# A change to a kernel

A Trainium2 kernel in Tile for eight cores. Each change is traced through the code before it is run; then its result is given, and at the end why.

## The inputs

From the reference program:

~~~python
D_MODEL = 1024
BATCH = 1
SEQ = 512
DEPTH = 1
GRID_W = 64
CTX_LEN = 256
HEAD_DIM = 64
A_HEADS = 4
A_KV_HEADS = 2
A_WIDTH = A_HEADS * HEAD_DIM
A_KV_WIDTH = A_KV_HEADS * HEAD_DIM
HY_WIDTH = 256
HY_ORDER = 2
HY_IN = (HY_ORDER + 1) * HY_WIDTH
HY_BANDS = 16
HY_EMB_DIM = 1 + 2 * HY_BANDS
HY_HIDDEN = 64
HY_FILTER_CH = 2 * HY_ORDER * HY_WIDTH
HY_FAST_DECAY = 0.3
HY_SLOW_DECAY = 1.5
HY_TARGET = 1e-2
D_HEADS = 4
D_VALUE_DIM = 2 * HEAD_DIM
D_WIDTH = D_HEADS * D_VALUE_DIM
D_QK_WIDTH = D_HEADS * 2 * HEAD_DIM
MIX_WIDTH = A_WIDTH + HY_WIDTH + D_WIDTH
IN_SPLITS = (A_WIDTH, A_WIDTH + A_KV_WIDTH, A_WIDTH + 2 * A_KV_WIDTH, A_WIDTH + 2 * A_KV_WIDTH + HY_IN, A_WIDTH + 2 * A_KV_WIDTH + HY_IN + D_QK_WIDTH, A_WIDTH + 2 * A_KV_WIDTH + HY_IN + 2 * D_QK_WIDTH)
IN_WIDTH = A_WIDTH + 2 * A_KV_WIDTH + HY_IN + 2 * D_QK_WIDTH + D_WIDTH
D_FF = 2816
ROPE_THETA = 10000.0
Q_BLOCK = 128
EPS = 1e-6
kernel_name = 'hybrid_parallel_heads_flow_block'
~~~

## The kernel

This version passes the check below. Parts that the changes do not touch are left out, as marked.

~~~python
import math
import ml_dtypes
import numpy as np
import concourse.bass as bass
from concourse import mybir
F32 = mybir.dt.float32
F32R = mybir.dt.float32r
BF16 = mybir.dt.bfloat16
ACT = mybir.ActivationFunctionType
ALU = mybir.AluOpType
AX = mybir.AxisListType
EPS = 1e-6
# ... lines 13 to 25 left out
def _tables():
    t = np.arange(512)
    inv = 10000.0 ** (-np.arange(16, dtype=np.float32) / 16)
    ang = np.concatenate([(t // 64)[:, None] * inv, (t % 64)[:, None] * inv], -1).astype(np.float32)
    rope = np.zeros((128, 2, 72), np.float32)
    for p in range(128):
        f = (p % 64) // 2
        if f < 16:
            rope[p, 0, 0:8], rope[p, 1, 0:8] = np.cos(ang)[::64, f], np.sin(ang)[::64, f]
        else:
            rope[p, 0, 8:], rope[p, 1, 8:] = np.cos(ang)[:64, f], np.sin(ang)[:64, f]
    om = 2 * math.pi * (np.arange(512) + 0.5) / 1024
    th = om[:, None] * (t + 0.5)[None, :]
    dft = np.stack([np.cos(th), np.sin(th)], 1).astype(ml_dtypes.bfloat16)
    ph = (om / 2).reshape(4, 128).T
    rot = np.stack([np.cos(ph), np.sin(ph)], 1).astype(np.float32)
    tt = (t / 511.0).astype(np.float32)
    w = (2.0 * math.pi * t / 512).astype(np.float32)
    bands = np.linspace(1e-4, 15, 16).astype(np.float32)
    z = np.concatenate([tt[None], np.cos(bands[:, None] * w), -np.sin(bands[:, None] * w)], 0).astype(np.float32)
    dl = np.linspace(math.log(1e-2) / 1.5, math.log(1e-2) / 0.3, 256).astype(np.float32)
    decay = np.exp(-tt[:, None] * np.abs(dl)[None]).astype(np.float32)
    ident = np.eye(128, dtype=np.float32)
    L = np.zeros((128, 128), np.float32)
    for i in range(64):
        L[2 * i + 1, 2 * i] = -1.0
        L[2 * i, 2 * i + 1] = 1.0
    bo = np.zeros((128, 128), np.float32)
    bo[:64, :64] = 1
    bo[64:, 64:] = 1
    msk = np.zeros((128, 3, 128), np.float32)
# ... lines 57 to 73 stand in the diff
    kvh = pid // 4
    V, S, G, T, Q = nc.vector, nc.scalar, nc.gpsimd, nc.tensor, nc.sync
    with (
        tc.sbuf_pool(name="sb", bufs=1) as sb,
# ... lines 78 to 83 stand in the diff
        def tl(name, shape, dt=F32, on=None, at=0):
            size = int(np.prod(shape[1:])) * (2 if dt == BF16 else 4)
            size = (size + 31) // 32 * 32
            if on is None:
                off = top[0]
                top[0] += size
                REG[name] = (off, size)
            else:
                off = REG[on][0] + at
                assert at + size <= REG[on][1], (name, on, at, size, REG[on])
# ... lines 94 to 100 stand in the diff
        def psb(shape=(128, 512), dt=F32):
# ... lines 102 to 107 stand in the diff
        S.dma_start(out=v1[0:8, :], in_=ins["c"][0].rearrange("(k p) -> k p", p=128))
        S.dma_start(out=v1[8:16, :], in_=ins["c_ctx"][:].rearrange("(k p) -> k p", p=128))
# ... lines 110 to 117 stand in the diff
        win = ins["w_in"][0]
# ... lines 119 to 165 stand in the diff
        V.tensor_copy(onesr[:], onesf[:])
        m4f = tl("m4f", [96, 4], F32)
        V.memset(m4f[:], 0.0)
        V.memset(m4f[0:64, 0:2], 1.0)
# ... lines 170 to 196 stand in the diff
        V.tensor_tensor(sl[:], v1T[:, 0:16], sg[:], op=ALU.mult)
        s4v = s4[:].rearrange("p k (v h) -> p v k h", v=2)
        slv = sl[:].rearrange("p (v k) -> p v k", v=2)
        V.tensor_copy(s4v[:, :, :, 0], slv)
        V.tensor_tensor(s4v[:, :, :, 1], slv, s4v[:, :, :, 0], op=ALU.subtract)
        V.tensor_copy(mine[:, 0:768].rearrange("p (k j) -> p k j", k=8), pxt[:])
        pA = psb([128, 2, 4])
        for b in range(2):
            for k in range(8):
                mm(pA[:, b, :], wmA[:, k, b * 128:(b + 1) * 128], s4[:, k, :], k == 0, k == 7)
        mA = tl("mA", [128, 2, 2])
        V.tensor_reduce(mA[:], pA[:].rearrange("p b (v h) -> p b v h", v=2), axis=AX.X, op=ALU.add)
        V.tensor_tensor(mA[:], mA[:], v1T[:, 24:26].unsqueeze(2).to_broadcast([128, 2, 2]), op=ALU.add)
        EA = tl("EA", [128, 8, 4])
# ... lines 211 to 218 stand in the diff
        lw(96, 128, head * 128 + 1280)
        lw(480, 64, kvh * 64 + 384)
# ... lines 221 to 247 stand in the diff
            Q.dma_start(out=woX[64 + 32 * h:96 + 32 * h, h], in_=wout[256:512, :].rearrange("(k p) n -> p k n", p=32))
        wmB = tl("wmB", [128, 8, 4, 128], BF16)
        for j in range(4):
            Q.dma_start(out=wmB[:, :, j, :], in_=wmod[:, bass.ds(pid * 128 + (2048 + 1024 * j), 128)].rearrange("(k p) n -> p k n", p=128))
# ... lines 252 to 286 stand in the diff
        V.scalar_tensor_tensor(am[:], scv, 1.0, v1T[:, 16:24].unsqueeze(2).to_broadcast([128, 8, 2]), op0=ALU.add, op1=ALU.mult)
        sh4 = tl("sh4", [128, 8, 2, 2], BF16)
        V.tensor_copy(sh4[:, :, :, 0], shv)
        V.tensor_tensor(sh4[:, :, :, 1], shv, sh4[:, :, :, 0], op=ALU.subtract)
        WH = tl("WH", [128, 8, 672], BF16)
        WL = tl("WL", [128, 8, 384], BF16)
        CH = tl("CH", [128, 8, 448], BF16)
# ... lines 294 to 376 stand in the diff
            mm(pss[:, 0:nl], bones[:], sq[:, 0:nl], True, False)
            mm(pss[:, 0:nl], onesr[0:4, :], rel, False, True)
# ... lines 379 to 384 stand in the diff
            t1 = tmp("f512", [128, 512])
            G.tensor_tensor(t1[:, 0:nl], k0f[:, 0:nl], gc, op=ALU.mult)
            t2 = tmp("f512", [128, 512])
            V.tensor_tensor(t2[:, 0:nl], psx[:, 0:nl], sn, op=ALU.mult)
# ... lines 389 to 424 stand in the diff
        V.tensor_reduce(hn[:], pn[:].rearrange("p (t d o) -> p o t d", t=4, d=2), axis=AX.XY, op=ALU.add)
# ... lines 426 to 510 stand in the diff
        S.activation(le[:], ls[:], ACT.Exp)
# ... lines 512 to 530 stand in the diff
                    for f in range(4):
                        mm(q[:, t, :], dft[:, f, a, t * 128:(t + 1) * 128], y[:, a, f, :], a == 0 and f == 0, a == 1 and f == 3)
            V.tensor_tensor(dst, q[:], gate, op=ALU.mult)
        def scores(q, k):
            p = psw()
            mm(p[:, 0:512], q, k[:, 0:512])
            mm(p[:, 512:768], q, k[:, 512:768])
            ng = tmp("ng", [128, 1], bufs=4)
            V.tensor_reduce(ng[:], p[:, 0:768], axis=AX.X, op=ALU.max, negate=True)
            pr = tmp("pr", [128, 768], BF16)
            rsum = tmp("rsum", [128, 1], bufs=4)
            S.activation(pr[:], p[:, 0:768], ACT.Exp, bias=ng[:], accum_out=rsum[:])
            return pr, rsum
        def values(pr, rsum, vcols, nv):
            pt = psb([128, 6, 128], BF16)
# ... lines 546 to 562 left out
        def out_a(t, pr, rsum):
# ... lines 564 to 566 left out
            jk = tmp("jka", [128, 64])
# ... lines 568 to 574 left out
        def out_d1(t, od, pr, rsum):
            po1, rc1 = values(pr, rsum, 64, 128)
            c1 = tmp("c1", [128, 1])
            V.tensor_tensor(c1[:], rc1[:], nlam[:], op=ALU.mult)
            V.scalar_tensor_tensor(od[:], po1[:, 0:128], c1[:], od[:], op0=ALU.mult, op1=ALU.add)
            jk = tmp("jkd", [128, 128])
# ... lines 581 to 620 left out
        EX = tl("EX", [128, 8, 6])
# ... lines 622 to 627 left out
        for t in range(4):
            r0 = 64 + 32 * (t // 2)
            c0 = 256 + 128 * (t % 2)
            T.transpose(pY[r0:r0 + 32, c0:c0 + 128], yhb[:, t, :], ident, tile_position=(0, r0))
        V.tensor_copy(yT[:], pY[:])
        with tc.collective(replica_groups=GROUPS, shared_outs=[EX[:], EY[:]], sems=2) as cc:
            s1, s2 = cc.sems
            i1 = cc.remote_dma_broadcast_einops(EX[:], sx[:], remote_sem=s1, repeat="R p f -> S p R f")
            i2 = cc.remote_dma_broadcast_einops(EY[:], yT[:], remote_sem=s2, repeat="R p f -> S p R f")
            cc.wait_inc(s1, i1, acquire=[EX[:]])
            cc.wait_inc(s2, i2, acquire=[EY[:]])
# ... lines 639 to 670 left out
        xg = tl("xg", [128, 513], BF16, on="WL", at=0)
# ... lines 672 to 678 left out
        ES = tl("ES", [128, 8, 4])
        EH = tl("EH", [128, 8, 513], BF16, on="WH", at=0)
        with tc.collective(replica_groups=GROUPS, shared_outs=[ES[:], EH[:]], sems=2) as cc:
            s1, s2 = cc.sems
            i1 = cc.remote_dma_broadcast_einops(ES[:], s2t[:], remote_sem=s1, repeat="R p f -> S p R f")
            i2 = cc.remote_dma_broadcast_einops(EH[:], xg[:], remote_sem=s2, repeat="R p f -> S p R f")
            cc.wait_inc(s1, i1, acquire=[ES[:]])
            cc.wait_inc(s2, i2, acquire=[EH[:]])
# ... lines 687 to 716 left out
        for b, (c0, n) in enumerate(blk):
# ... lines 718 to 720 left out
            pv = psb()
            for k in range(8):
                mm(pv[0:n, :], wup[:, k, 352 + c0:352 + c0 + n], hh[:, k, :], k == 0, k == 7)
            src, w0, w1, w2, bc = wcol[b]
# ... lines 725 to 741 left out
        ED = tl("ED", [128, 8, 512], BF16, on="WH", at=0)
        with tc.collective(replica_groups=GROUPS, shared_outs=[ED[:]], sems=1) as cc:
            (s1,) = cc.sems
            i1 = cc.remote_dma_broadcast_einops(ED[:], dn[:].rearrange("p s t f -> p s (t f)"), remote_sem=s1, rearrange="R p S f -> S p R f")
            cc.wait_inc(s1, i1, acquire=[ED[:]])
# ... lines 747 to 753 left out
        EO = tl("EO", [128, 4, 8, 128], BF16, on="dft", at=0)
        with tc.collective(replica_groups=GROUPS, shared_outs=[EO[:]], sems=1) as cc:
            (s1,) = cc.sems
            i1 = cc.remote_dma_broadcast_einops(EO[:], fb[:], remote_sem=s1, repeat="R p t f -> S p t R f")
            cc.wait_inc(s1, i1, acquire=[EO[:]])
        Q.dma_start(out=outs[0][0].rearrange("(t p) n -> p t n", p=128), in_=EO[:].rearrange("p t r f -> p t (r f)"))
~~~

## The check

Each version is built for the chip and then run in the instruction-level simulator with its race detector on. The run must end, and the outputs must be finite and agree with the reference within bounds. A version can fail by a data race, a semaphore race, a deadlock, NaN or inf, wrong values, a read of memory that it has not written, or a refusal by the build. The simulator fills memory that was never written with NaN and refuses most reads of bytes that still belong to an earlier tile. Tile gives a tile its slot at its first write; tiles of one tag take their slots in the order in which the code first writes them, while other ready work may be reordered; a deadlock over slots is found when the kernel is built.

## Change 1, to the kernel above

~~~diff
--- before.py
+++ after.py
@@ -57,17 +57,18 @@
     msk[:, 0, :64] = 1
     msk[:, 1, 64:96] = 1
     msk[:, 2, 96:] = 1
-    cst = np.concatenate([ident, L, bo, msk.reshape(128, 384)], 1).astype(ml_dtypes.bfloat16)
-    return rope, dft, rot, z, decay, cst
+    cst = np.concatenate([L, bo, msk.reshape(128, 384)], 1).astype(ml_dtypes.bfloat16)
+    return rope, dft, rot, z, decay, cst, ident.astype(ml_dtypes.bfloat16)
 def kernel(tc, ins, outs):
     nc = tc.nc
-    rope_h, dft_h, rot_h, z_h, decay_h, cst_h = _tables()
+    rope_h, dft_h, rot_h, z_h, decay_h, cst_h, id_h = _tables()
     rope_d = nc.inline_tensor(rope_h, "ropetab")
     dft_d = nc.inline_tensor(dft_h, "dfttab")
     rot_d = nc.inline_tensor(rot_h, "rottab")
     z_d = nc.inline_tensor(z_h, "ztab")
     decay_d = nc.inline_tensor(decay_h, "decaytab")
     cst_d = nc.inline_tensor(cst_h, "csttab")
+    id_d = nc.inline_tensor(id_h, "idtab")
     pid = nc.partition_id()
     half = pid % 2
     head = pid // 2
@@ -78,6 +79,7 @@
         tc.sbuf_pool(name="wk", bufs=2) as wk,
         tc.psum_pool(name="pw", bufs=2) as pw,
         tc.psum_pool(name="pb", bufs=4) as pb,
+        tc.manual_schedule(),
     ):
         REG = {}
         top = [0]
@@ -94,7 +96,7 @@
                 REG[name] = (off, size)
             return sb.tile(shape, dt, name=name, offset=off)
         def tmp(tag, shape, dt=F32, bufs=None):
-            nb = {"f512": 4, "k0": 1, "sq": 1, "rk": 1, "jk": 1}.get(tag, bufs)
+            nb = {"f512": 4, "k0": 2, "sq": 2, "rk": 1, "jk": 1}.get(tag, bufs)
             return wk.tile(shape, dt, name=tag, tag=tag, **({"bufs": nb} if nb else {}))
         def psw(shape=(128, 1024), dt=F32):
             return pw.tile(list(shape), dt, name="w", tag="w")
@@ -102,6 +104,9 @@
             return pb.tile(list(shape), dt, name="b", tag="b")
         def mm(o, l, r, st=True, sp=True):
             T.matmul(o, l, r, start=st, stop=sp)
+        ident_t = tl("ident_t", [128, 128], BF16)
+        S.dma_start(out=ident_t[:], in_=id_d[:, :])
+        ident = ident_t[:]
         xt = tl("xt", [96, 1024], BF16)
         Q.dma_start(out=xt[0:64, :], in_=ins["x"][0])
         v1 = tl("v1", [26, 128], BF16)
@@ -110,8 +115,7 @@
         Q.dma_start(out=xt[64:96, :], in_=ins["ctx"][0])
         S.dma_start(out=v1[16:24, :], in_=ins["norm1_g"][0].rearrange("(k p) -> k p", p=128))
         S.dma_start(out=v1[24:26, :], in_=ins["b_mod"][0, bass.ds(pid * 256, 256)].rearrange("(k p) -> k p", p=128))
-        cst = tl("cst", [128, 768], BF16)
-        Q.dma_start(out=cst[:], in_=cst_d[:, :])
+        S.preload_act_table_set("natural_log_exp_and_others")
         wmod = ins["w_mod"][0]
         wmA = tl("wmA", [128, 8, 256], BF16)
         Q.dma_start(out=wmA[:], in_=wmod[:, bass.ds(pid * 256, 256)].rearrange("(k p) n -> p k n", p=128))
@@ -119,47 +123,33 @@
         wi = tl("wi", [128, 8, 672], BF16)
         def lw(c0, n, off):
             Q.dma_start(out=wi[:, :, c0:c0 + n], in_=win[:, bass.ds(off, n)].rearrange("(k p) n -> p k n", p=128))
-        zt = tl("zt", [128, 512], F32)
-        G.dma_start(out=zt[0:33, :], in_=z_d[:, :])
-        fw1b = tl("fw1b", [33, 64], BF16)
-        G.dma_start(out=fw1b[:], in_=ins["hy_fw1"][0])
         v4 = tl("v4", [3, 64], BF16)
         G.dma_start(out=v4[0:1, :], in_=ins["hy_fb1"][:, :])
         G.dma_start(out=v4[1:2, :], in_=ins["hy_fb2"][:, :])
         G.dma_start(out=v4[2:3, :], in_=ins["hy_freq"][:, :])
+        fw1b = tl("fw1b", [33, 64], BF16)
+        G.dma_start(out=fw1b[:], in_=ins["hy_fw1"][0])
+        zt = tl("zt", [128, 512], F32)
+        G.dma_start(out=zt[0:33, :], in_=z_d[:, :])
         fw2b = tl("fw2b", [64, 64], BF16)
         G.dma_start(out=fw2b[:], in_=ins["hy_fw2"][0])
         lw(352, 128, head * 128 + 1792)
         lw(288, 64, kvh * 64 + 256)
         lw(224, 64, head * 64)
+        cst = tl("cst", [128, 640], BF16)
+        masks = cst[:, 256:640].rearrange("p (a b) -> p a b", a=3)
+        Q.dma_start(out=cst[:, 0:256], in_=cst_d[:, 0:256])
         v2 = tl("v2", [24, 128], BF16)
+        rt = tl("rt", [128, 2, 72], F32)
+        Q.dma_start(out=rt[:], in_=rope_d[:, :, :])
         Q.dma_start(out=v2[0:1, :].rearrange("p (a n) -> p a n", a=2), in_=ins["kn_d"][:, :].unsqueeze(1).to_broadcast([1, 2, 64]))
         Q.dma_start(out=v2[1:2, 0:64], in_=ins["qn_a"][:, :])
         Q.dma_start(out=v2[1:2, 64:128], in_=ins["kn_a"][:, :])
         Q.dma_start(out=v2[2:3, :].rearrange("p (a n) -> p a n", a=2), in_=ins["qn_d"][:, :].unsqueeze(1).to_broadcast([1, 2, 64]))
-        Q.dma_start(out=v2[3:4, :], in_=ins["norm2_g"][:, :])
-        Q.dma_start(out=v2[4:8, :], in_=ins["b_mod"][0].rearrange("(j n) -> j n", n=1024)[2:6, bass.ds(pid * 128, 128)])
-        for tap in range(3):
-            Q.dma_start(out=v2[8 + 2 * tap:10 + 2 * tap, :], in_=ins["ffn_conv_w"][0, tap, 0:256].rearrange("(b n) -> b n", b=2))
-        Q.dma_start(out=v2[14:16, :], in_=ins["ffn_conv_b"][0, 0:256].rearrange("(b n) -> b n", b=2))
-        Q.dma_start(out=v2[16:24, :], in_=ins["g_out"][0].rearrange("(b n) -> b n", b=8))
-        rot = tl("rot", [128, 2, 4], F32)
-        Q.dma_start(out=rot[:], in_=rot_d[:, :, :])
-        rt = tl("rt", [128, 2, 72], F32)
-        Q.dma_start(out=rt[:], in_=rope_d[:, :, :])
-        fw3b = tl("fw3b", [65, 4, 32], BF16)
-        Q.dma_start(out=fw3b[0:64], in_=ins["hy_fw3"][0].rearrange("k (g c) -> k g c", g=4)[:, :, bass.ds(pid * 32, 32)])
-        Q.dma_start(out=fw3b[64:65], in_=ins["hy_fb3"][:, :].rearrange("k (g c) -> k g c", g=4)[:, :, bass.ds(pid * 32, 32)])
-        dec = tl("dec", [128, 4, 32], F32)
-        Q.dma_start(out=dec[:], in_=decay_d[:, bass.ds(pid * 32, 32)].rearrange("(k p) c -> p k c", p=128))
+        epst = tl("epst", [128, 1], F32)
+        V.memset(epst[:], EPS)
         one1 = tl("one1", [128, 1], F32)
         V.memset(one1[:], 1.0)
-        warm = tl("warm", [128, 1], F32)
-        S.activation(warm[:], one1[:], ACT.Ln)
-        epst = tl("epst", [128, 1], F32)
-        V.memset(epst[:], EPS)
-        ident = cst[:, 0:128]
-        masks = cst[:, 384:768].rearrange("p (a b) -> p a b", a=3)
         onesf = tl("onesf", [128, 128], F32)
         V.memset(onesf[:], 1.0)
         onesr = tl("onesr", [128, 128], F32R)
@@ -170,27 +160,34 @@
         V.memset(m4f[64:96, 2:4], 1.0)
         m4 = tl("m4", [96, 4], F32R)
         V.tensor_copy(m4[:], m4f[:])
+        mine = tl("mine", [128, 770], BF16)
+        V.memset(mine[96:128, 768:770], 0.0)
+        identf = tl("identf", [128, 128], F32)
+        V.tensor_copy(identf[:], ident)
+        identf = identf[:]
+        h1 = tl("h1", [128, 512])
+        h2f = tl("h2f", [128, 512])
+        G.memset(h2f[64:65, :], 1.0)
+        woX = tl("woX", [128, 2, 8, 128], BF16)
+        u0 = tl("u0", [96, 514])
+        V.memset(u0[:, 0:1], 0.0)
+        V.memset(u0[:, 513:514], 0.0)
         def vec_t(src, r, w, name):
             p = psb([128, 128], BF16)
             T.transpose(p[0:w, 0:r], src, ident[0:r, 0:r])
             o = tl(name, [w, r], F32)
             V.tensor_copy(o[:], p[0:w, 0:r])
             return o
-        mine = tl("mine", [128, 770], BF16)
-        V.memset(mine[96:128, 768:770], 0.0)
         XC = tl("XC", [128, 8, 768], BF16)
+        v1T = vec_t(v1[:], 26, 128, "v1T")
+        sg = tl("sg", [128, 16])
+        S.activation(sg[:], v1T[:, 0:16], ACT.Exp, scale=-1.0)
         jk = tl("jk0", [96, 1024], BF16, on="XC", at=0)
         S.activation(jk[:], xt[:], ACT.Square, accum_out=mine[0:96, 768:770].bitcast(F32))
-        v1T = vec_t(v1[:], 26, 128, "v1T")
         pxt = psb([128, 8, 96], BF16)
         for k in range(8):
             T.transpose(pxt[:, k, :], xt[:, k * 128:(k + 1) * 128], ident[0:96, 0:96])
-        identf = tl("identf", [128, 128], F32)
-        V.tensor_copy(identf[:], ident)
-        identf = identf[:]
         s4 = tl("s4", [128, 8, 4], BF16)
-        sg = tl("sg", [128, 16])
-        S.activation(sg[:], v1T[:, 0:16], ACT.Exp, scale=-1.0)
         V.tensor_scalar(sg[:], sg[:], 1.0, None, op0=ALU.add)
         V.reciprocal(sg[:], sg[:])
         sl = tl("sl", [128, 16])
@@ -211,8 +208,8 @@
         XG = tl("XG", [128, 8, 770], BF16)
         with tc.collective(replica_groups=GROUPS, shared_outs=[EA[:], XG[:]], sems=2) as cc:
             s1, s2 = cc.sems
+            i1 = cc.remote_dma_broadcast_einops(EA[:], mA[:].rearrange("p a b -> p (a b)"), remote_sem=s1, repeat="R p f -> S p R f")
             i2 = cc.remote_dma_broadcast_einops(XG[:], mine[:], remote_sem=s2, repeat="R p f -> S p R f")
-            i1 = cc.remote_dma_broadcast_einops(EA[:], mA[:].rearrange("p a b -> p (a b)"), remote_sem=s1, repeat="R p f -> S p R f")
             cc.wait_inc(s1, i1, acquire=[EA[:]])
             cc.wait_inc(s2, i2, acquire=[XG[:]])
         V.memset(wi[0:1, 0, 96:97], 0.0)
@@ -221,27 +218,40 @@
         lw(544, 128, head * 128 + 2304)
         for j in range(3):
             lw(32 * j, 32, pid * 32 + (512 + 256 * j))
-        dft = tl("dft", [128, 4, 2, 512], BF16)
-        Q.dma_start(out=dft[:], in_=dft_d[:, :, :].rearrange("(k p) a f -> p k a f", p=128))
+        fw3b = tl("fw3b", [65, 4, 32], BF16)
+        Q.dma_start(out=fw3b[0:64], in_=ins["hy_fw3"][0].rearrange("k (g c) -> k g c", g=4)[:, :, bass.ds(pid * 32, 32)])
+        Q.dma_start(out=fw3b[64:65], in_=ins["hy_fb3"][:, :].rearrange("k (g c) -> k g c", g=4)[:, :, bass.ds(pid * 32, 32)])
+        dec = tl("dec", [128, 4, 32], F32)
+        Q.dma_start(out=dec[:], in_=decay_d[:, bass.ds(pid * 32, 32)].rearrange("(k p) c -> p k c", p=128))
+        rot = tl("rot", [128, 2, 4], F32)
+        Q.dma_start(out=rot[:], in_=rot_d[:, :, :])
+        Q.dma_start(out=v2[3:4, :], in_=ins["norm2_g"][:, :])
+        Q.dma_start(out=v2[4:8, :], in_=ins["b_mod"][0].rearrange("(j n) -> j n", n=1024)[2:6, bass.ds(pid * 128, 128)])
+        for tap in range(3):
+            Q.dma_start(out=v2[8 + 2 * tap:10 + 2 * tap, :], in_=ins["ffn_conv_w"][0, tap, 0:256].rearrange("(b n) -> b n", b=2))
+        Q.dma_start(out=v2[14:16, :], in_=ins["ffn_conv_b"][0, 0:256].rearrange("(b n) -> b n", b=2))
+        Q.dma_start(out=v2[16:24, :], in_=ins["g_out"][0].rearrange("(b n) -> b n", b=8))
         v3 = tl("v3", [8, 96], BF16)
         Q.dma_start(out=v3[0:3, :].rearrange("t (g c) -> t g c", g=3), in_=ins["hy_conv_w"][0].rearrange("t (g c) -> t g c", g=3)[:, :, bass.ds(pid * 32, 32)])
         Q.dma_start(out=v3[3:4, :].rearrange("t (g c) -> t g c", g=3), in_=ins["hy_conv_b"][:, :].rearrange("t (g c) -> t g c", g=3)[:, :, bass.ds(pid * 32, 32)])
+        dft = tl("dft", [128, 4, 2, 512], BF16)
+        Q.dma_start(out=dft[:], in_=dft_d[:, :, :].rearrange("(k p) a f -> p k a f", p=128))
         Q.dma_start(out=v3[4:7, :], in_=ins["ffn_conv_w"][0, :, 256:352])
         Q.dma_start(out=v3[7:8, :], in_=ins["ffn_conv_b"][:, 256:352])
+        hbias = tl("hbias", [128, 2, 32], BF16)
+        Q.dma_start(out=hbias[:], in_=ins["hy_bias"][0:1].to_broadcast([128, 2, 32]))
+        Q.dma_start(out=cst[:, 256:640], in_=cst_d[:, 256:640])
+        lamv = tl("lamv", [128, 4, 64], BF16)
+        for j, n in enumerate(("lam_q1", "lam_k1", "lam_q2", "lam_k2")):
+            Q.dma_start(out=lamv[:, j, :], in_=ins[n][0:1, :].to_broadcast([128, 64]))
         v5 = tl("v5", [8, 128], BF16)
         for h in range(2):
             Q.dma_start(out=v5[:].rearrange("(a g) n -> a g n", g=2)[:, h, 0:64], in_=ins["g_out"][0, 0:256].rearrange("(b n) -> b n", b=4))
         for h in range(2):
             Q.dma_start(out=v5[:, 64 + 32 * h:96 + 32 * h], in_=ins["g_out"][0, 256:512].rearrange("(b n) -> b n", b=8))
-        lamv = tl("lamv", [128, 4, 64], BF16)
-        for j, n in enumerate(("lam_q1", "lam_k1", "lam_q2", "lam_k2")):
-            Q.dma_start(out=lamv[:, j, :], in_=ins[n][0:1, :].to_broadcast([128, 64]))
-        hbias = tl("hbias", [128, 2, 32], BF16)
-        Q.dma_start(out=hbias[:], in_=ins["hy_bias"][0:1].to_broadcast([128, 2, 32]))
         wout = ins["w_out"][0]
         woD = tl("woD", [128, 4, 128], BF16)
         Q.dma_start(out=woD[:], in_=wout[512:1024, :].rearrange("(k p) n -> p k n", p=128))
-        woX = tl("woX", [128, 2, 8, 128], BF16)
         G.memset(woX[:], 0.0)
         for h in range(2):
             Q.dma_start(out=woX[0:64, h].rearrange("p (a g) n -> p a g n", g=2)[:, :, h, :], in_=wout[0:256, :].rearrange("(k p) n -> p k n", p=64))
@@ -252,35 +262,43 @@
         wup = tl("wup", [128, 8, 704], BF16)
         for j in range(2):
             Q.dma_start(out=wup[:, :, j * 352:(j + 1) * 352], in_=ins["w_up"][0][:, bass.ds(pid * 352 + 2816 * j, 352)].rearrange("(k p) n -> p k n", p=128))
-        wdn = tl("wdn", [128, 3, 1024], BF16)
-        Q.dma_start(out=wdn[:, 0:2, :], in_=ins["w_down"][0, 0:256, :].rearrange("(k p) n -> p k n", p=128))
-        Q.dma_start(out=wdn[0:96, 2, :], in_=ins["w_down"][0, 256:352, :])
-        v4T = vec_t(v4[:], 3, 64, "v4T")
         fw1f = tl("fw1f", [33, 64])
         V.tensor_copy(fw1f[:], fw1b[:])
         fw2f = tl("fw2f", [64, 64])
         V.tensor_copy(fw2f[:], fw2b[:])
+        v4T = vec_t(v4[:], 3, 64, "v4T")
         frq = tl("frq", [64, 1])
         V.tensor_scalar(frq[:], v4T[:, 2:3], 1.0 / (2 * math.pi), None, op0=ALU.mult)
-        h1 = tl("h1", [128, 512])
-        h2f = tl("h2f", [128, 512])
-        V.memset(h2f[64:65, :], 1.0)
-        def sine(dst, ps, bias):
+        def sine(dst, ps, bias, E):
             u = tmp("f512", [128, 512])
             u = u[0:64]
             V.tensor_scalar(u[:], ps, bias, frq[:], op0=ALU.add, op1=ALU.mult)
             n = tmp("f512", [128, 512])
             n = n[0:64]
-            V.tensor_scalar(n[:], u[:], 12582912.0, None, op0=ALU.add)
-            V.tensor_scalar(n[:], n[:], 12582912.0, None, op0=ALU.subtract)
-            V.tensor_tensor(u[:], u[:], n[:], op=ALU.subtract)
-            S.activation(dst, u[:], ACT.Sin, scale=6.2831850)
+            E.tensor_scalar(n[:], u[:], 12582912.0, None, op0=ALU.add)
+            E.tensor_scalar(n[:], n[:], 12582912.0, None, op0=ALU.subtract)
+            E.tensor_tensor(u[:], u[:], n[:], op=ALU.subtract)
+            return lambda: S.activation(dst, u[:], ACT.Sin, scale=6.2831850)
         p = psb()
         mm(p[0:64, :], fw1f[:], zt[0:33, :])
-        sine(h1[0:64, :], p[0:64, :], v4T[:, 0:1])
-        p = psb()
-        mm(p[0:64, :], fw2f[:], h1[0:64, :])
-        sine(h2f[0:64, :], p[0:64, :], v4T[:, 1:2])
+        sine(h1[0:64, :], p[0:64, :], v4T[:, 0:1], V)()
+        p_mlp2 = psb()
+        mm(p_mlp2[0:64, :], fw2f[:], h1[0:64, :])
+        v2Ta = vec_t(v2[0:3, :], 3, 128, "v2Ta")
+        V.tensor_scalar(v2Ta[0:64, 1:2], v2Ta[0:64, 1:2], 0.125, None, op0=ALU.mult)
+        V.tensor_scalar(v2Ta[:, 2:3], v2Ta[:, 2:3], 0.125, None, op0=ALU.mult)
+        bones = tl("bones", [128, 128], F32R)
+        gcos, Lg = [], []
+        def table(name, src):
+            o = tl(name, [128, 512])
+            ov = o[:].rearrange("p (r c) -> p r c", r=8)
+            G.tensor_tensor(ov, src[:, 0:8].unsqueeze(2).to_broadcast([128, 8, 64]), src[:, 8:72].unsqueeze(1).to_broadcast([128, 8, 64]), op=ALU.add)
+            return o
+        sint = table("sint", rt[:, 1, :])
+        for j in range(3):
+            g = tl("rtg%d" % j, [128, 72])
+            V.tensor_scalar(g[:], rt[:, 0, :], v2Ta[:, j:j + 1], None, op0=ALU.mult)
+            gcos.append(table("gcos%d" % j, g))
         shv = EA[:, 0:4, :].rearrange("p r (b v) -> p (r b) v", v=2)
         scv = EA[:, 4:8, :].rearrange("p r (b v) -> p (r b) v", v=2)
         am = tl("am", [128, 8, 2])
@@ -294,83 +312,68 @@
         CL = tl("CL", [128, 8, 256], BF16)
         for k in range(8):
             w = wi[:, k, 224:480]
+            S.activation(WH[:, k, 224:480], w, ACT.Copy, scale=am[:, k, 0:1])
             S.activation(CH[:, k, 0:256], w, ACT.Copy, scale=am[:, k, 1:2])
-            V.tensor_scalar(WH[:, k, 224:480], w, am[:, k, 0:1], None, op0=ALU.mult)
             V.scalar_tensor_tensor(WL[:, k, 128:384], w, am[:, k, 0:1], WH[:, k, 224:480], op0=ALU.mult, op1=ALU.subtract)
             V.scalar_tensor_tensor(CL[:, k, :], w, am[:, k, 1:2], CH[:, k, 0:256], op0=ALU.mult, op1=ALU.subtract)
+            if k == 2:
+                sin2 = sine(h2f[0:64, :], p_mlp2[0:64, :], v4T[:, 1:2], G)
+        sin2()
+        S.preload_act_table_set("natural_log_exp_and_others")
+        xg = XG[:, :, 0:768].rearrange("p r (k t) -> p r k t", k=8)
+        lat = lambda k: xg[:, :, k, 0:64]
+        ctx = lambda k: xg[:, :, k, 64:96]
         lnr = tl("lnr", [96, 8])
         S.activation(lnr[:], XG[0:96, :, 768:770].bitcast(F32).rearrange("p r o -> p (r o)"), ACT.Ln, scale=1.0 / 1024, bias=epst[0:96])
         rr = tl("rr", [96, 2, 8])
+        S.activation(rr[:, 1], lnr[:], ACT.Exp, scale=0.5)
         S.activation(rr[:, 0], lnr[:], ACT.Exp, scale=-0.5)
-        S.activation(rr[:, 1], lnr[:], ACT.Exp, scale=0.5)
-        rdg = tl("rdg", [96, 2, 8, 96], F32R, on="XC", at=2048)
-        for j in range(2):
+        rdg = tl("rdg", [96, 2, 8, 96], F32R)
+        for j in (1, 0):
             G.tensor_tensor(rdg[:, j], identf[0:96, 0:96].unsqueeze(1).to_broadcast([96, 8, 96]), rr[:, j].unsqueeze(2).to_broadcast([96, 8, 96]), op=ALU.mult)
-        rb = tl("rb", [128, 768])
-        ri = tl("ri", [4, 768], F32R)
-        for j, (lhs, dst, m) in enumerate(((onesr[0:96, :], rb, 128), (m4[:], ri, 4))):
-            p = psw([128, 2, 512])
-            for b in range(2):
-                mm(p[0:m, b, 0:384], lhs, rdg[:, j, 4 * b:4 * b + 4, :].rearrange("p r t -> p (r t)"))
-            pv = p[0:m, :, 0:384].rearrange("p b (q t) -> p b q t", t=96)
-            S.activation(dst[:, 0:512].rearrange("p (b q t) -> p b q t", b=2, q=4), pv[:, :, :, 0:64], ACT.Copy)
-            S.activation(dst[:, 512:768].rearrange("p (b q t) -> p b q t", b=2, q=4), pv[:, :, :, 64:96], ACT.Copy)
-        re = tl("re", [4, 768], F32R)
-        S.activation(re[:], ri[:].bitcast(F32), ACT.Square, scale=math.sqrt(32 * EPS))
-        pr6 = psb([128, 6])
-        for i in range(6):
-            mm(pr6[:, i:i + 1], rb[0:1, i * 128:(i + 1) * 128], one1[0:1, :])
-        r6 = tl("r6", [128, 6])
-        V.tensor_copy(r6[:], pr6[:])
+            if j:
+                G.tensor_copy(XC[:, :, 512:768].rearrange("p k (r t) -> p r k t", r=8), xg[:, :, :, 64:96])
         for k in range(8):
-            S.activation(WH[:, k, 0:224], wi[:, k, 0:224], ACT.Copy, scale=am[:, k, 0:1])
+            S.activation(CH[:, k, 256:448], wi[:, k, 480:672], ACT.Copy, scale=am[:, k, 1:2])
+        for k in range(8):
+            V.tensor_scalar(WH[:, k, 96:224], wi[:, k, 96:224], am[:, k, 0:1], None, op0=ALU.mult)
             V.scalar_tensor_tensor(WL[:, k, 0:128], wi[:, k, 96:224], am[:, k, 0:1], WH[:, k, 96:224], op0=ALU.mult, op1=ALU.subtract)
-            G.tensor_scalar(WH[:, k, 480:672], wi[:, k, 480:672], am[:, k, 0:1], None, op0=ALU.mult)
-            G.tensor_scalar(CH[:, k, 256:448], wi[:, k, 480:672], am[:, k, 1:2], None, op0=ALU.mult)
-        v2T = vec_t(v2[:], 24, 128, "v2T")
-        V.tensor_scalar(v2T[0:64, 1:2], v2T[0:64, 1:2], 0.125, None, op0=ALU.mult)
-        V.tensor_scalar(v2T[:, 2:3], v2T[:, 2:3], 0.125, None, op0=ALU.mult)
-        bones = tl("bones", [128, 128], F32R)
-        V.tensor_copy(bones[:], cst[:, 256:384])
-        def table(name, src):
-            o = tl(name, [128, 512])
-            ov = o[:].rearrange("p (r c) -> p r c", r=8)
-            G.tensor_tensor(ov, src[:, 0:8].unsqueeze(2).to_broadcast([128, 8, 64]), src[:, 8:72].unsqueeze(1).to_broadcast([128, 8, 64]), op=ALU.add)
-            return o
-        sint = table("sint", rt[:, 1, :])
-        gcos, Lg = [], []
         for j in range(3):
             lg = tl("Lg%d" % j, [128, 128], F32R)
-            V.tensor_scalar(lg[:], cst[:, 128:256], v2T[:, j:j + 1], None, op0=ALU.mult)
+            V.tensor_scalar(lg[:], cst[:, 0:128], v2Ta[:, j:j + 1], None, op0=ALU.mult)
             Lg.append(lg)
-            g = tl("rtg%d" % j, [128, 72])
-            V.tensor_scalar(g[:], rt[:, 0, :], v2T[:, j:j + 1], None, op0=ALU.mult)
-            gcos.append(table("gcos%d" % j, g))
-        xg = XG[:, :, 0:768].rearrange("p r (k t) -> p r k t", k=8)
-        pb0 = psw([128, 2, 512])
-        for k in range(8):
-            mm(pb0[0:4, 0, 0:256], sh4[:, k].rearrange("p v h -> p (v h)"), wi[:, k, 224:480], k == 0, k == 7)
+        V.tensor_copy(bones[:], cst[:, 128:256])
         brow = tl("brow", [4, 672], F32R)
-        S.activation(brow[:, 224:480], pb0[0:4, 0, 0:256], ACT.Copy)
-        def proj(p, c0, n, lat, ctx, ril, ric):
-            for k in range(8):
+        ri = tl("ri", [4, 768], F32R)
+        rb = tl("rb", [128, 768])
+        b2T, qT, kT = tl("b2T", [128, 768], F32R), tl("qT", [128, 256], F32R), tl("kT", [128, 768], F32R)
+        def proj(p, c0, n, lat, ctx, ks, last=None):
+            for k in ks:
                 mm(p[:, 0:n], WH[:, k, c0:c0 + 128], lat(k), k == 0, False)
                 mm(p[:, 0:n], WL[:, k, c0 - 96:c0 + 32], lat(k), False, False)
                 if ctx:
                     mm(p[:, 512:768], CH[:, k, c0 - 224:c0 - 96], ctx(k), k == 0, False)
                     mm(p[:, 512:768], CL[:, k, c0 - 224:c0 - 96], ctx(k), False, False)
-            mm(p[:, 0:n], brow[:, c0:c0 + 128], ril, False, True)
-            if ctx:
-                mm(p[:, 512:768], brow[:, c0:c0 + 128], ric, False, True)
-        b2T, qT, kT = tl("b2T", [128, 768], F32R), tl("qT", [128, 256], F32R), tl("kT", [128, 768], F32R)
-        def evac(p, n, tag):
+            if last is not None:
+                mm(p[:, 0:n], brow[:, c0:c0 + 128], last, False, True)
+                if ctx:
+                    mm(p[:, 512:768], brow[:, c0:c0 + 128], ri[:, 512:768], False, True)
+        def unmix(dst, p, m, copy):
+            pv = p[0:m].rearrange("p (b q) t -> p b q t", b=2)
+            for d0, d1, t0, t1 in ((0, 512, 0, 64), (512, 768, 64, 96)):
+                copy(dst[:, d0:d1].rearrange("p (b q t) -> p b q t", b=2, q=4), pv[:, :, :, t0:t1])
+        def bias_rows(c0, n):
+            p = psb()
+            for k in range(8):
+                mm(p[0:4, 0:n], sh4[:, k].rearrange("p v h -> p (v h)"), wi[:, k, c0:c0 + n], k == 0, k == 7)
+            V.tensor_copy(brow[:, c0:c0 + n], p[0:4, 0:n])
+        def evac(p, n):
             k0 = tmp("k0", [128, 768], F32R)
             V.tensor_copy(k0[:, 0:n], p[:, 0:n])
             sq = tmp("sq", [128, 768], F32R)
             S.activation(sq[:, 0:n], p[:, 0:n], ACT.Square)
             return k0, sq
-        def normrope(j, k0, sq, n, nl, rel, rec, gc, sn, dst):
-            k0f = k0[:].bitcast(F32)
+        def norm_pe(j, k0, sq, n, nl, rel, rec):
             psx = psb()
             mm(psx[:, 0:nl], Lg[j][:], k0[:, 0:nl])
             pss = psw()
@@ -379,6 +382,9 @@
             if n > nl:
                 mm(pss[:, nl:n], bones[:], sq[:, nl:n], True, False)
                 mm(pss[:, nl:n], onesr[0:4, :], rec, False, True)
+            return psx, pss
+        def norm_ew(j, k0, psx, pss, n, nl, gc, sn, dst):
+            k0f = k0[:].bitcast(F32)
             rk = tmp("rk", [128, 768])
             S.activation(rk[:, 0:n], pss[:, 0:n], ACT.Ln, scale=1.0 / 64)
             S.activation(rk[:, 0:n], rk[:, 0:n], ACT.Exp, scale=-0.5)
@@ -389,36 +395,94 @@
             V.tensor_tensor(t2[:, 0:nl], t2[:, 0:nl], t1[:, 0:nl], op=ALU.add)
             V.tensor_tensor(dst[:, 0:nl], t2[:, 0:nl], rk[:, 0:nl], op=ALU.mult)
             if n > nl:
-                V.scalar_tensor_tensor(dst[:, nl:n], k0f[:, nl:n], v2T[:, j:j + 1], rk[:, nl:n], op0=ALU.mult, op1=ALU.mult)
-        lat = lambda k: xg[:, :, k, 0:64]
-        ctx = lambda k: xg[:, :, k, 64:96]
-        pk = psw()
-        proj(pk, 352, 512, lat, ctx, ri[:, 0:512], ri[:, 512:768])
-        e0 = evac(pk, 768, 0)
-        pk = psw()
-        proj(pk, 224, 512, lat, ctx, ri[:, 0:512], ri[:, 512:768])
-        e1 = evac(pk, 768, 1)
-        normrope(0, *e0, 768, 512, re[:, 0:512], re[:, 512:768], gcos[0][:], sint[:], kT)
-        pb1 = psw([128, 2, 512])
-        for b, (c0, n) in enumerate(((0, 224), (480, 192))):
+                V.scalar_tensor_tensor(dst[:, nl:n], k0f[:, nl:n], v2Ta[:, j:j + 1], rk[:, nl:n], op0=ALU.mult, op1=ALU.mult)
+        p0, p1 = psw(), psw()
+        proj(p0, 352, 512, lat, ctx, range(0, 8))
+        bias_rows(224, 256)
+        proj(p1, 224, 512, lat, ctx, range(0, 5))
+        for (c0, c1, r0) in ((0, 512, 0), (512, 768, 4)):
+            pass
+        prr = [psb([128, 4, 96]), psb([128, 4, 96])]
+        for b in range(2):
+            mm(prr[b][0:4], m4[:], rdg[:, 1, 4 * b:4 * b + 4, :].rearrange("p r t -> p (r t)"))
+            for d0, t0, nt in ((0, 0, 64), (512, 64, 32)):
+                V.tensor_copy(ri[:, d0 + 4 * nt * b:d0 + 4 * nt * (b + 1)].rearrange("p (q t) -> p q t", q=4), prr[b][0:4, :, t0:t0 + nt])
+        re = tl("re", [4, 768], F32R)
+        S.activation(re[:], ri[:].bitcast(F32), ACT.Square, scale=math.sqrt(32 * EPS))
+        proj(p1, 224, 512, lat, ctx, range(5, 6))
+        proj(p0, 352, 512, lat, ctx, (), ri[:, 0:512])
+        e0 = evac(p0, 768)
+        proj(p1, 224, 512, lat, ctx, range(6, 8), ri[:, 0:512])
+        bias_rows(0, 224)
+        pq = psb()
+        qlat = lambda k: xg[:, bass.ds(half * 4, 4), k, 0:64]
+        hq = bass.ds(half * 256, 256)
+        proj(pq, 96, 256, qlat, None, range(0, 6))
+        n0 = norm_pe(0, *e0, 768, 512, re[:, 0:512], re[:, 512:768])
+        for k in range(8):
+            V.tensor_scalar(WH[:, k, 480:672], wi[:, k, 480:672], am[:, k, 0:1], None, op0=ALU.mult)
+        e1 = evac(p1, 768)
+        V.tensor_copy(XC[:, :, 0:512].rearrange("p k (r t) -> p r k t", r=8), xg[:, :, :, 0:64])
+        norm_ew(0, e0[0], *n0, 768, 512, gcos[0][:], sint[:], kT)
+        proj(pq, 96, 256, qlat, None, range(6, 8), ri[:, hq])
+        for b in range(2):
+            pr = psb([128, 4, 96])
+            mm(pr[:], onesr[0:96, :], rdg[:, 0, 4 * b:4 * b + 4, :].rearrange("p r t -> p (r t)"))
+            for d0, t0, nt in ((0, 0, 64), (512, 64, 32)):
+                S.activation(rb[:, d0 + 4 * nt * b:d0 + 4 * nt * (b + 1)].rearrange("p (q t) -> p q t", q=4), pr[:, :, t0:t0 + nt], ACT.Copy)
+        n1 = norm_pe(1, *e1, 768, 512, re[:, 0:512], re[:, 512:768])
+        e2 = evac(pq, 256)
+        norm_ew(1, e1[0], *n1, 768, 512, gcos[1][:], sint[:], b2T)
+        qaT = tl("qaT", [128, 256], F32R)
+        G.tensor_copy(qaT[64:128, :], b2T[0:64, hq].bitcast(F32))
+        bias_rows(480, 192)
+        pr6 = psb([128, 6])
+        for i in range(6):
+            mm(pr6[:, i:i + 1], rb[0:1, i * 128:(i + 1) * 128], one1[0:1, :])
+        r6 = tl("r6", [128, 6])
+        V.tensor_copy(r6[:], pr6[:])
+        vt = tl("vt", [128, 6, 192], BF16)
+        def vproj(i):
+            p = psb()
             for k in range(8):
-                mm(pb1[0:4, b, 0:n], sh4[:, k].rearrange("p v h -> p (v h)"), wi[:, k, c0:c0 + n], k == 0, k == 7)
-            S.activation(brow[:, c0:c0 + n], pb1[0:4, b, 0:n], ACT.Copy)
-        pq = psb()
-        proj(pq, 96, 256, lambda k: xg[:, bass.ds(half * 4, 4), k, 0:64], None, ri[:, bass.ds(half * 256, 256)], None)
-        e2 = evac(pq, 256, 2)
-        normrope(1, *e1, 768, 512, re[:, 0:512], re[:, 512:768], gcos[1][:], sint[:], b2T)
-        qaT = tl("qaT", [128, 256], F32R)
-        V.tensor_copy(qaT[64:128, :], b2T[0:64, bass.ds(half * 256, 256)].bitcast(F32))
+                mm(p[:, 0:192], XC[:, k, i * 128:(i + 1) * 128], WH[:, k, 480:672] if i < 4 else CH[:, k, 256:448], k == 0, False)
+            mm(p[:, 0:192], ri[:, i * 128:(i + 1) * 128], brow[:, 480:672], False, True)
+            S.activation(vt[:, i, :], p[:, 0:192], ACT.Copy, scale=r6[:, i:i + 1])
+        vproj(0)
+        n2 = norm_pe(2, *e2, 256, 256, re[:, hq], None)
+        norm_ew(2, e2[0], *n2, 256, 256, gcos[2][:, hq], sint[:, hq], qT)
+        for k in range(8):
+            V.tensor_scalar(WH[:, k, 0:96], wi[:, k, 0:96], am[:, k, 0:1], None, op0=ALU.mult)
+        for i in range(1, 6):
+            vproj(i)
+        wdn = tl("wdn", [128, 3, 1024], BF16, on="rdg")
+        Q.dma_start(out=wdn[:, 0:2, :], in_=ins["w_down"][0, 0:256, :].rearrange("(k p) n -> p k n", p=128))
+        Q.dma_start(out=wdn[0:96, 2, :], in_=ins["w_down"][0, 256:352, :])
+        v3T = vec_t(v3[:], 8, 96, "v3T")
+        ph = psb()
+        for k in range(8):
+            mm(ph[0:96, :], WH[:, k, 0:96], lat(k), k == 0, False)
+        mm(ph[0:96, :], brow[:, 0:96], ri[:, 0:512], False, True)
+        V.tensor_tensor(u0[:, 1:513], ph[0:96, :], rb[0:96, 0:512], op=ALU.mult)
+        u1 = tl("u1", [96, 512], on="zt")
+        S.activation(u1[:], u0[:, 1:513], ACT.Identity, scale=v3T[:, 1:2], bias=v3T[:, 3:4])
+        V.scalar_tensor_tensor(u1[:], u0[:, 0:512], v3T[:, 0:1], u1[:], op0=ALU.mult, op1=ALU.add)
+        ub = tl("ub", [96, 512], BF16, on="wmA", at=3072)
+        V.scalar_tensor_tensor(ub[:], u0[:, 2:514], v3T[:, 2:3], u1[:], op0=ALU.mult, op1=ALU.add)
         fw3f = tl("fw3f", [65, 128])
         V.tensor_copy(fw3f[:], fw3b[:].rearrange("k g c -> k (g c)"))
         pf = psb([128, 4, 128])
         for i in range(4):
             mm(pf[:, i, :], h2f[0:65, i * 128:(i + 1) * 128], fw3f[:])
-        hf = tl("hf", [128, 4, 4, 32])
+        hf = tl("hf", [128, 4, 4, 32], on="xt")
         V.tensor_tensor(hf[:], pf[:].rearrange("p t (g c) -> p t g c", g=4), dec[:].unsqueeze(2).to_broadcast([128, 4, 4, 32]), op=ALU.mult)
-        ha = tl("ha", [128, 512], F32R)
+        ha = tl("ha", [128, 512], F32R, on="wmA", at=0)
         S.activation(ha[:], hf[:].rearrange("p t g c -> p (t g c)"), ACT.Abs)
+        put = psb([128, 4, 96], BF16)
+        for i in range(4):
+            T.transpose(put[:, i, :], ub[:, i * 128:(i + 1) * 128], ident[0:96, 0:96])
+        ut = tl("ut", [128, 4, 96], BF16)
+        V.tensor_copy(ut[:], put[:])
         pn = psb()
         mm(pn[:], onesr[:], ha[:])
         hn = tl("hn", [128, 64])
@@ -426,85 +490,35 @@
         V.tensor_scalar(hn[:], hn[:], EPS, 512.0, op0=ALU.add, op1=ALU.mult)
         V.reciprocal(hn[:], hn[:])
         V.memset(hf[0:1, 0, 2:4, :], 0.0)
-        hpm = tl("hpm", [128, 4, 2, 64], BF16)
+        hpm = tl("hpm", [128, 4, 2, 64], BF16, on="wmA", at=2048)
         hfv = hf[:].rearrange("p t (d o) c -> p t d (o c)", d=2)
-        G.tensor_tensor(hpm[:, :, 0, :], hfv[:, :, 0, :], hfv[:, :, 1, :], op=ALU.add)
-        G.tensor_tensor(hpm[:, :, 1, :], hfv[:, :, 0, :], hfv[:, :, 1, :], op=ALU.subtract)
-        vt = tl("vt", [128, 6, 192], BF16)
-        V.tensor_copy(XC[:, :, 0:512].rearrange("p k (r t) -> p r k t", r=8), xg[:, :, :, 0:64])
-        G.tensor_copy(XC[:, :, 512:768].rearrange("p k (r t) -> p r k t", r=8), xg[:, :, :, 64:96])
-        for i in range(6):
-            p = psb()
-            for k in range(8):
-                mm(p[:, 0:192], XC[:, k, i * 128:(i + 1) * 128], WH[:, k, 480:672] if i < 4 else CH[:, k, 256:448], k == 0, False)
-            mm(p[:, 0:192], ri[:, i * 128:(i + 1) * 128], brow[:, 480:672], False, True)
-            if i % 2:
-                S.activation(vt[:, i, :], p[:, 0:192], ACT.Copy, scale=r6[:, i:i + 1])
-            else:
-                V.tensor_scalar(vt[:, i, :], p[:, 0:192], r6[:, i:i + 1], None, op0=ALU.mult)
-        normrope(2, *e2, 256, 256, re[:, bass.ds(half * 256, 256)], None, gcos[2][:, bass.ds(half * 256, 256)], sint[:, bass.ds(half * 256, 256)], qT)
+        V.tensor_tensor(hpm[:, :, 0, :], hfv[:, :, 0, :], hfv[:, :, 1, :], op=ALU.add)
+        V.tensor_tensor(hpm[:, :, 1, :], hfv[:, :, 0, :], hfv[:, :, 1, :], op=ALU.subtract)
+        hb5 = tl("hb5", [128, 64])
+        G.tensor_scalar(hb5[:], hbias[:].rearrange("p a b -> p (a b)"), 1.0 / 512, None, op0=ALU.mult)
+        rotn = tl("rotn", [128, 2, 4, 64], on="h1")
+        G.tensor_tensor(rotn[:], rot[:].unsqueeze(3).to_broadcast([128, 2, 4, 64]), hn[:].unsqueeze(1).unsqueeze(1).to_broadcast([128, 2, 4, 64]), op=ALU.mult)
         kc = []
         for a in range(2):
             p = psb([128, 4, 128])
             for f in range(4):
                 for k in range(4):
                     mm(p[:, f, :], dft[:, k, a, f * 128:(f + 1) * 128], hpm[:, k, :, :].rearrange("p a b -> p (a b)"), k == 0, k == 3)
-            o = tl("kc%d" % a, [128, 4, 2, 64], on=("hf", "h1")[a])
-            S.activation(o[:].rearrange("p f a b -> p f (a b)"), p[:], ACT.Copy)
-            kc.append(o)
+            kc.append(p)
         Kr = tl("Kr", [128, 4, 64])
         Ki = tl("Ki", [128, 4, 64])
         ka = tl("ka", [128, 4, 64], on="h2f", at=0)
         kb = tl("kb", [128, 4, 64], on="h2f", at=1024)
-        G.tensor_tensor(Kr[:], kc[0][:, :, 0, :], rot[:, 0].unsqueeze(2).to_broadcast([128, 4, 64]), op=ALU.mult)
-        G.tensor_tensor(ka[:], kc[1][:, :, 0, :], rot[:, 1].unsqueeze(2).to_broadcast([128, 4, 64]), op=ALU.mult)
+        V.tensor_tensor(Kr[:], kc[0][:, :, 0:64], rotn[:, 0], op=ALU.mult)
+        V.tensor_tensor(Ki[:], kc[0][:, :, 64:128], rotn[:, 1], op=ALU.mult)
+        V.tensor_tensor(ka[:], kc[1][:, :, 0:64], rotn[:, 1], op=ALU.mult)
+        V.tensor_tensor(kb[:], kc[1][:, :, 64:128], rotn[:, 0], op=ALU.mult)
         G.tensor_tensor(Kr[:], Kr[:], ka[:], op=ALU.add)
-        G.tensor_tensor(Ki[:], kc[0][:, :, 1, :], rot[:, 1].unsqueeze(2).to_broadcast([128, 4, 64]), op=ALU.mult)
-        G.tensor_tensor(kb[:], kc[1][:, :, 1, :], rot[:, 0].unsqueeze(2).to_broadcast([128, 4, 64]), op=ALU.mult)
+        G.tensor_tensor(Kr[:], Kr[:], hb5[:].unsqueeze(1).to_broadcast([128, 4, 64]), op=ALU.add)
         G.tensor_tensor(Ki[:], Ki[:], kb[:], op=ALU.subtract)
-        hnb = hn[:].unsqueeze(1).to_broadcast([128, 4, 64])
-        G.tensor_tensor(Kr[:], Kr[:], hnb, op=ALU.mult)
-        G.tensor_tensor(Ki[:], Ki[:], hnb, op=ALU.mult)
-        hb5 = tl("hb5", [128, 64])
-        G.tensor_scalar(hb5[:], hbias[:].rearrange("p a b -> p (a b)"), 1.0 / 512, None, op0=ALU.mult)
-        G.tensor_tensor(Kr[:], Kr[:], hb5[:].unsqueeze(1).to_broadcast([128, 4, 64]), op=ALU.add)
-        KR, KI = [], []
-        for o in range(2):
-            a = tl("KR%d" % o, [128, 2, 4, 32])
-            b = tl("KI%d" % o, [128, 2, 4, 32])
-            G.tensor_copy(a[:, 0], Kr[:, :, o * 32:(o + 1) * 32])
-            G.tensor_copy(a[:, 1], Kr[:, :, o * 32:(o + 1) * 32])
-            G.tensor_copy(b[:, 0], Ki[:, :, o * 32:(o + 1) * 32])
-            G.tensor_scalar(b[:, 1], Ki[:, :, o * 32:(o + 1) * 32], -1.0, None, op0=ALU.mult)
-            KR.append(a)
-            KI.append(b)
-        v3T = vec_t(v3[:], 8, 96, "v3T")
-        ph = psb()
-        for k in range(8):
-            mm(ph[0:96, :], WH[:, k, 0:96], lat(k), k == 0, False)
-        mm(ph[0:96, :], brow[:, 0:96], ri[:, 0:512], False, True)
-        u0 = tl("u0", [96, 514])
-        V.memset(u0[:, 0:1], 0.0)
-        V.memset(u0[:, 513:514], 0.0)
-        V.tensor_tensor(u0[:, 1:513], ph[0:96, :], rb[0:96, 0:512], op=ALU.mult)
-        u1 = tl("u1", [96, 512], on="zt")
-        S.activation(u1[:], u0[:, 1:513], ACT.Identity, scale=v3T[:, 1:2], bias=v3T[:, 3:4])
-        V.scalar_tensor_tensor(u1[:], u0[:, 0:512], v3T[:, 0:1], u1[:], op0=ALU.mult, op1=ALU.add)
-        ub = tl("ub", [96, 512], BF16)
-        V.scalar_tensor_tensor(ub[:], u0[:, 2:514], v3T[:, 2:3], u1[:], op0=ALU.mult, op1=ALU.add)
-        put = psb([128, 4, 96], BF16)
-        for i in range(4):
-            T.transpose(put[:, i, :], ub[:, i * 128:(i + 1) * 128], ident[0:96, 0:96])
-        ut = tl("ut", [128, 4, 96], BF16)
-        V.tensor_copy(ut[:], put[:])
-        v5T = vec_t(v5[:], 8, 128, "v5T")
-        G.tensor_tensor(woD[:], woD[:], v2T[:, 20:24].unsqueeze(2).to_broadcast([128, 4, 128]), op=ALU.mult)
-        G.tensor_scalar(woD[:], woD[:], 0.8, None, op0=ALU.mult)
-        for h in range(2):
-            G.tensor_tensor(woX[:, h], woX[:, h], v5T[:].unsqueeze(2).to_broadcast([128, 8, 128]), op=ALU.mult)
         lq = tl("lq", [128, 2, 64])
         lv = lamv[:].rearrange("p (a b) n -> p a b n", a=2)
-        V.tensor_tensor(lq[:], lv[:, :, 0, :], lv[:, :, 1, :], op=ALU.mult)
+        G.tensor_tensor(lq[:], lv[:, :, 0, :], lv[:, :, 1, :], op=ALU.mult)
         ls = tl("ls", [128, 2])
         V.tensor_reduce(ls[:], lq[:], axis=AX.X, op=ALU.add)
         le = tl("le", [128, 2])
@@ -512,19 +526,26 @@
         nlam = tl("nlam", [128, 1])
         V.tensor_tensor(nlam[:], le[:, 1:2], le[:, 0:1], op=ALU.subtract)
         V.tensor_scalar(nlam[:], nlam[:], -0.2, None, op0=ALU.add)
+        v2T = vec_t(v2[:], 24, 128, "v2T")
+        v5T = vec_t(v5[:], 8, 128, "v5T")
+        V.tensor_scalar(v2T[:, 20:24], v2T[:, 20:24], 0.8, None, op0=ALU.mult)
+        G.tensor_tensor(woD[:], woD[:], v2T[:, 20:24].unsqueeze(2).to_broadcast([128, 4, 128]), op=ALU.mult)
+        for h in range(2):
+            G.tensor_tensor(woX[:, h], woX[:, h], v5T[:].unsqueeze(2).to_broadcast([128, 8, 128]), op=ALU.mult)
         def fftconv(o, src, gate, dst):
             p = psb([128, 2, 4, 32])
             for a in range(2):
                 for f in range(4):
                     for k in range(4):
                         mm(p[:, a, f, :], dft[:, k, a, f * 128:(f + 1) * 128], src[:, k, :], k == 0, k == 3)
+            k0, k1 = o * 32, (o + 1) * 32
             y1 = tmp("y1", [128, 2, 4, 32])
-            V.tensor_tensor(y1[:], p[:], KR[o][:], op=ALU.mult)
+            V.tensor_tensor(y1[:], p[:], Kr[:, :, k0:k1].unsqueeze(1).to_broadcast([128, 2, 4, 32]), op=ALU.mult)
             y2 = tmp("y2", [128, 2, 4, 32])
-            V.tensor_tensor(y2[:, 0], p[:, 1], KI[o][:, 0], op=ALU.mult)
-            V.tensor_tensor(y2[:, 1], p[:, 0], KI[o][:, 1], op=ALU.mult)
+            V.tensor_tensor(y2[:], p[:], Ki[:, :, k0:k1].unsqueeze(1).to_broadcast([128, 2, 4, 32]), op=ALU.mult)
             y = tmp("yy", [128, 2, 4, 32], BF16)
-            V.tensor_tensor(y[:], y1[:], y2[:], op=ALU.add)
+            V.tensor_tensor(y[:, 0], y1[:, 0], y2[:, 1], op=ALU.add)
+            V.tensor_tensor(y[:, 1], y1[:, 1], y2[:, 0], op=ALU.subtract)
             q = psb([128, 4, 32])
             for t in range(4):
                 for a in range(2):
~~~

### Trace

1. Hunks, in order.
- `_tables`/`kernel`: `ident` leaves `cst` for `idtab`; `cst` becomes L, bo, masks.
- Pools: `tc.manual_schedule()` is added; `k0` and `sq` go from 1 to 2 buffers.
- Loads: `ident_t` is added, an activation table is preloaded, `cst` is 640 wide, several DMAs move.
- Start: `h1`, `h2f`, `woX`, `u0` are declared earlier; `v1T` goes before `jk`.
- Collective: the EA broadcast is issued before the XG one.
- Weights and sine: `v2Ta`, a deferred Sin, tables on G.
- Projections: `proj` is split over k, `norm_pe`/`norm_ew` are split, `rdg` is its own tile, `rb` and `ri` go through `psb`.
- Hyena: `hf`, `ha`, `hpm`, `ub`, `rotn`, `wdn` alias older tiles; `kc` stays in PSUM; KR/KI vanish.
- `fftconv`: the sign moves into the last subtraction.

2. Constant offsets. `[L, bo, msk.reshape(128, 384)]` puts L at 0:128, bo at 128:256, masks at 256:640. Readers are `cst[:, 0:128]` for Lg, `cst[:, 128:256]` for `bones`, and `masks = cst[:, 256:640]`. DMAs `cst[:, 0:256]` and `cst[:, 256:640]` cover all. `ident_t` is written by `S.dma_start` before the first transpose. These agree.

3. Is v2 read before it is written? `v2Ta` takes `v2[0:3, :]`: row 0 is loaded whole, row 1 as 0:64 and 64:128, row 2 whole, all earlier in the text. Rows 3, 4:8, 8:14, 14:16 and 16:24 are loaded after the collective, before the full `v2T`. The 0.125 scalings now act on `v2Ta`, which gcos, Lg and the context part of `norm_ew` read. The 0.8 goes on `v2T[:, 20:24]` before the woD product, replacing the later multiply; other readers of those columns are not printed.

4. Manual order makes slot life the main question. A pw tile is 4096 bytes, two banks; two take four, and the four pb tiles take the rest.
- pw: p0 and p1 fill both. `n0` needs a third; `e0 = evac(p0, 768)` stands before it and holds p0's last reads. `n1` needs p1 freed; `e1 = evac(p1, 768)` precedes it. `n2` needs n0's pss, last read in `norm_ew(0, ...)`, earlier.
- pb: `p_mlp2` lives across the v2Ta transpose and ends at k == 2, where V reads it into u. Then come a bias tile, two `prr`, another bias tile, pq. With pq open, psx of n0 lives to `norm_ew(0)`; the two `pr` tiles follow; then psx of n1. In the order of the code, at most three are live there.
- kc holds two, both read before `fftconv` takes p and q.

5. One worry in that count: with strict rotation pq is tile 4 and psx of n1 tile 8, the same slot, while `e2 = evac(pq, 256)` comes after n1. The pool allocates from free slots, so another slot serves. Even a wait would be met: V's pq copy needs pq's matmuls, already issued on TensorE, and S's Square the same; neither has an n1 consumer in front of it. No cycle.

6. wk tags. k0 trips: e0, e1, then e2, which reuses e0's buffer; its last reader is in `norm_ew(0)`, printed before e2. The sq of e0 ends in `norm_pe(0)`. f512 has four: the deferred sine keeps u until `sin2()`, before any t1 or t2. The single rk is freed by dst before the next `norm_ew`. These fit.

7. Aliases, in bytes. hf 4·4·32·4 = 2048 on xt 1024·2 = 2048; xt's last reads are the pxt transposes and the Square. wmA is 4096: ha 0–2048, hpm 2048–3072, ub 3072–4096, all after the pA matmuls. rotn 2048 on h1, last read for p_mlp2. ka and kb 1024 each on h2f, after pf. wdn 3·1024·2 = 6144 on rdg 2·8·96·4 = 6144; its DMA is printed after both `rdg[:, 0]` matmuls. jk0 on XC ends before G's first XC write. None of the old tiles is read later in printed code. Space shrinks: k0 and sq add 6144, but KR/KI, hf, ha, hpm and ub free more.

8. Accumulation groups. p0 has start at k == 0 in each of its two banks, k 0..7, and the closing brow matmuls come from the call with `()`. p1 runs 0..4, then 5, then 6..7 and the close; pq 0..5, 6..7 and the close. Could interleaving clear bits? The Trainium skill's PSUM page says `first_mm` clears the written bank's quadrants; each of these tiles has its own banks, so no open group is touched. brow 224:480 precedes the p0 and p1 closes; brow 0:224 precedes pq's; brow 480:672 precedes vproj.

9. Indices. c0 = 352: WL 256:384, CH and CL 128:256. c0 = 96: WL 0:128. WH 480:672 and CH 256:448 are filled before `vproj(0)`, WH 0:96 before ph. ri for b = 1: 256:512 from d0 = 0 and 640:768 from d0 = 512. Row 1 of rdg, exp(+0.5), still meets m4; row 0 meets onesr.

10. Arithmetic. Kr was (kc0·rot0 + kc1·rot1)·hn + hb5; rotn carries hn and hb5 is added after. Ki = kc0·rot1·hn − kc1·rot0·hn. In `fftconv`, y0 = p0·Kr + p1·Ki and y1 = p1·Kr − p0·Ki, equal to the former negated KI form.

11. Operands. G must not meet PSUM: in `sine`, V reads `ps` and G touches only u and n; the kc products are on V with one PSUM input each; table, rotn, lq and hb5 are SBUF. `G.tensor_copy(qaT[64:128, :], b2T[0:64, hq]...)` crosses partitions. The skill's GPSIMD page maps ordinary work to native partitions and does not state a ban on differing start partitions for a copy; this stays a residual risk. Back-to-back dependent G instructions across cores need a semaphore, which Tile inserts.

12. Activation tables. Sin runs in the first sine and `sin2()`; the preload follows `sin2()`, before Ln. Copy in between is filler in every set, by the skill's ScalarE page.

13. Collective. i1 and i2 keep their own semaphores and `wait_inc` pairs; mA and mine are both complete in the text before. All cores issue the same order, so the swap leaves no cross wait. The body of the attention code is left out; its slot order under manual scheduling cannot be counted.

14. Weighing. No printed line yields a failure. The riskiest new access is wdn's DMA over rdg, closed by its position after the rb loop's matmuls; next is the partition-moving G copy. The unseen attention code under fixed order leaves some chance of a slot deadlock. The forecast is that the version should pass.

Verdict before the run: it passes the check (chance of passing: 73 in 100).

### Result

The version passed the check.

## Why change 1 passed

A near version deadlocked:

~~~text
concourse.bass_interp.DeadlockException: Deadlock detected!
Tile k0_556 (needed by I-557, InstTensorCopy from kernel.py::372) is waiting for a slot of tag 'k0' (without tag= or offset=, a tile's tag is its name) of pool 'wk' (bufs=1); all of that tag's slots are held by k0_504.
If the tiles on a line above must be live at the same time, raise bufs= for their tag or give some of them another tag.
Core 0, ins I-559, InstActivation from kernel.py::374 deadlocked waiting for instruction I-557, InstTensorCopy from kernel.py::372 to complete in instruction I-559
[cut]
~~~

From that version to this one (the hunks that bear on the fault; 3 others are left out):

~~~diff
--- before.py
+++ after.py
@@ -97,5 +97,5 @@
             return sb.tile(shape, dt, name=name, offset=off)
         def tmp(tag, shape, dt=F32, bufs=None):
-            nb = {"f512": 4, "k0": 1, "sq": 1, "rk": 1, "jk": 1}.get(tag, bufs)
+            nb = {"f512": 4, "k0": 2, "sq": 2, "rk": 1, "jk": 1}.get(tag, bufs)
             return wk.tile(shape, dt, name=tag, tag=tag, **({"bufs": nb} if nb else {}))
         def psw(shape=(128, 1024), dt=F32):
~~~

The easiest place to break was the single `k0` slot under `tc.manual_schedule()`. The order is `e0 = evac(p0, 768)`, `n0 = norm_pe(0, ...)`, `e1 = evac(p1, 768)`, then `norm_ew(0, e0[0], ...)`. That last call still reads e0's k0 through `k0f`, on G for `t1` and on V for the context columns. e1's `V.tensor_copy(k0[:, 0:n], p[:, 0:n])` stands in front of it on VectorE, which the Trainium skill's TensorE page describes as strict FIFO.

With one slot, that copy waits for the V reader queued behind it. The near run shows the wait: `k0_556`, needed by I-557, waits while `k0_504` holds the tag with `bufs=1`. These are likely e1's and e0's tiles; I-559 is likely e1's Square, waiting on that copy.

`"k0": 2` gives e1 its own slot. e2 takes e0's: `e2 = evac(pq, 256)` comes after all of `norm_ew(0, ...)`, so no third is needed. `sq` did not need its second slot for this: e0's `sq` is read only in `norm_pe(0, ...)`, before e1.

The deciding rule, a tile waits until its tag's slot is released, comes from the message; the order comes from the code.

The trace in hindsight. The forecast was right. Step 6 decides it: its k0 trips, with e2 reusing e0's buffer after `norm_ew(0)`, are correct. It does not say why one buffer fails, that e1's copy precedes `norm_ew(0)` on V, and step 14 ranks the wdn alias as riskiest instead.

Step 5 leans on free-slot allocation, but also gives an order argument that holds alone. Steps 13 and 14 leave the slot order of the left-out attention body open. The pass settles that doubt about a slot deadlock, and for the checker the G copy into `qaT[64:128, :]` of step 11; it says nothing of the chip.

To carry over. When a change fixes the schedule by hand and a second tile of a tag is written before the first one's last reader, count the slots of that tag along each engine's queue: the writer must not stand ahead of the reader that frees its slot.
